# A change to a kernel

A Trainium2 kernel in Tile for eight cores. Each change is traced through the code before it is run; then its result is given, and at the end why.

## The inputs

From the reference program:

~~~python
D_MODEL = 1024
BATCH = 1
SEQ = 256
DEPTH = 2
ATT_HEADS = 8
ATT_KV_HEADS = 2
HEAD_DIM = 64
WINDOW = 128
ATT_BLOCK = 128
ATT_WIDTH = ATT_HEADS * HEAD_DIM
KV_WIDTH = ATT_KV_HEADS * HEAD_DIM
CONV_WIDTH = 512
CONV_K = 3
POOL_SIZES = (2, 4, 8, 16)
POOL_GROUP = 128
POOL_WIDTH = 512
SGU_GROUPS = 4
SGU_CHUNK = 128
SGU_WIDTH = 512
SGU_GROUP = SGU_WIDTH // SGU_GROUPS
N_BRANCH = 4
BRANCH_WIDTH = 512
IN_COLS = ATT_WIDTH + 2 * KV_WIDTH + 3 * CONV_WIDTH + POOL_WIDTH + 2 * SGU_WIDTH + N_BRANCH * D_MODEL
FFN_HIDDEN = 2816
N_EXPERTS = 8
TOP_K = 2
N_DENSE = (DEPTH + 1) // 2
N_MOE = DEPTH // 2
RMS_EPS = 1e-6
NEG_INF = -1e30
kernel_name = "hybrid_gated_multimixer_moe_trunk"
_drawn_inputs = setup_float32
def setup_float32(seed: int = 0) -> dict:
    key = jax.random.key(0)
    ks = jax.random.split(key, 24)
    nrm = lambda k, shape, scale: jax.random.normal(k, shape, jnp.float32) * scale
    gain = lambda k, shape: 1.0 + 0.05 * jax.random.normal(k, shape, jnp.float32)
    return {
        "x": nrm(ks[0], (BATCH, SEQ, D_MODEL), 1.0),
        "ln_mix_g": gain(ks[1], (DEPTH, D_MODEL)),
        "w_in": nrm(ks[2], (DEPTH, D_MODEL, IN_COLS), D_MODEL ** -0.5),
        "attn_sinks": nrm(ks[3], (DEPTH, ATT_HEADS), 1.0),
        "conv_w": nrm(ks[4], (DEPTH, CONV_K, CONV_WIDTH), CONV_K ** -0.5),
        "pool_w": nrm(ks[5], (DEPTH, len(POOL_SIZES), POOL_GROUP, POOL_GROUP), POOL_GROUP ** -0.5),
        "pool_scale": gain(ks[6], (DEPTH, POOL_WIDTH)),
        "sgu_w": nrm(ks[7], (DEPTH, SGU_GROUPS, SGU_CHUNK, SGU_CHUNK), SGU_CHUNK ** -0.5),
        "sgu_b": gain(ks[8], (DEPTH, SGU_GROUPS, SGU_CHUNK)),
        "w_branch": nrm(ks[9], (DEPTH, N_BRANCH, BRANCH_WIDTH, D_MODEL), BRANCH_WIDTH ** -0.5),
        "w_out": nrm(ks[10], (DEPTH, D_MODEL, D_MODEL), D_MODEL ** -0.5),
        "ln_ffn_g": gain(ks[11], (DEPTH, D_MODEL)),
        "dense_w_gate": nrm(ks[12], (N_DENSE, D_MODEL, FFN_HIDDEN), D_MODEL ** -0.5),
        "dense_w_up": nrm(ks[13], (N_DENSE, D_MODEL, FFN_HIDDEN), D_MODEL ** -0.5),
        "dense_w_down": nrm(ks[14], (N_DENSE, FFN_HIDDEN, D_MODEL), FFN_HIDDEN ** -0.5),
        "router_w": nrm(ks[15], (N_MOE, D_MODEL, N_EXPERTS), D_MODEL ** -0.5),
        "router_b": nrm(ks[16], (N_MOE, N_EXPERTS), 0.01),
        "moe_w_gate": nrm(ks[17], (N_MOE, N_EXPERTS, D_MODEL, FFN_HIDDEN), D_MODEL ** -0.5),
        "moe_w_up": nrm(ks[18], (N_MOE, N_EXPERTS, D_MODEL, FFN_HIDDEN), D_MODEL ** -0.5),
        "moe_w_down": nrm(ks[19], (N_MOE, N_EXPERTS, FFN_HIDDEN, D_MODEL), FFN_HIDDEN ** -0.5),
        "ln_final_g": gain(ks[20], (D_MODEL,)),
    }
def setup_float32(seed=0):
    import zlib
    import numpy as np
    out = dict(_drawn_inputs(seed))
    spreads = {}
    factors = {'attn_sinks': 2.871, 'router_b': 6.418}
    for name, (base, spread) in spreads.items():
        noise = np.random.default_rng([zlib.crc32(name.encode()), seed]).standard_normal(out[name].shape)
        drawn = base * np.exp(spread * noise) if base else spread * noise
        out[name] = __import__('jax').numpy.asarray(drawn.astype(out[name].dtype))
    for name, factor in factors.items():
        out[name] = (out[name] * factor).astype(out[name].dtype)
    return out
def setup_inputs():
    return {k: jnp.asarray(v).astype(jnp.bfloat16) for k, v in setup_float32(0).items()}
~~~

## The kernel

This version passes the check below. Parts that the changes do not touch are left out, as marked.

~~~python
import ml_dtypes
import numpy as np
import concourse.bass as bass
from concourse import mybir
F32 = mybir.dt.float32
BF = mybir.dt.bfloat16
F32R = mybir.dt.float32r
ALU = mybir.AluOpType
ACTF = mybir.ActivationFunctionType
AX = mybir.AxisListType
D = 1024
S = 256
IN_COLS = 7936
COL_Q, COL_K, COL_V, COL_C, COL_P, COL_U, COL_SV, COL_G = 0, 512, 640, 768, 2304, 2816, 3328, 3840
FH = 352
EH = 2816
NHT = 22
CAP = 96
EPS = 1e-6
ALL = ("core_a", "core_b", "hbm")
PAIR = ("core_a", "core_b")
def input_shard_spec():
    return {
        "attn_sinks": (None, ALL),
        "conv_w": (None, None, ALL),
        "pool_w": (None, PAIR, None, "hbm"),
        "pool_scale": (None, ALL),
        "sgu_w": (None, PAIR, None, None),
        "sgu_b": (None, PAIR, None),
        "w_branch": (None, "hbm", None, PAIR),
        "w_out": (None, None, ALL),
        "ln_ffn_g": (None, ALL),
        "dense_w_gate": (None, None, ALL),
        "dense_w_up": (None, None, ALL),
        "dense_w_down": (None, ALL, None),
        "moe_w_gate": (None, ALL, None, None),
        "moe_w_up": (None, ALL, None, None),
        "moe_w_down": (None, ALL, None, None),
    }
def _tables():
    p = np.arange(128)[:, None]
    f = np.arange(128)[None, :]
    ident = (p == f).astype(np.float32)
    neg = -1e30
    m_prev = np.where(f > p, 0.0, neg)
    m_cur = np.where(f <= p, 0.0, neg)
    tab = np.concatenate([ident, m_cur, m_prev], axis=1)
    bands = []
    t = np.arange(256)[None, :]
    s = np.arange(256)[:, None]
    for w in (2, 4, 8, 16):
        cnt = np.minimum(t + 1, w)
        m = ((s <= t) & (s > t - w)) / cnt - (s == t)
        bands.append(np.concatenate([m[:128, :128], m[:128, 128:], m[128:, 128:]], axis=1))
    bands = np.concatenate(bands, axis=1)
    sel = np.concatenate([np.broadcast_to(np.eye(8)[e][None, :], (128, 8)) for e in range(8)], axis=1)
    return (tab.astype(ml_dtypes.bfloat16), bands.astype(ml_dtypes.bfloat16),
            np.ascontiguousarray(sel, dtype=np.float32))
def kernel(tc, ins, outs):
    nc = tc.nc
    out = outs[0]
    pe, dve, act, pool_e, sp = nc.tensor, nc.vector, nc.scalar, nc.gpsimd, nc.sync
    pid = sp.partition_id()
    tab_np, bands_np, sel_np = _tables()
    tab_d = nc.inline_tensor(tab_np, name="tab_c")
    bands_d = nc.inline_tensor(bands_np, name="bands_c")
    sel_d = nc.inline_tensor(sel_np, name="sel_c")
    import contextlib
    es = contextlib.ExitStack()
    ET = mybir.EngineType
    with es:
        cst = es.enter_context(tc.sbuf_pool(name="cst", bufs=1))
        exch = es.enter_context(tc.sbuf_pool(name="exch", bufs=1))
        wts = es.enter_context(tc.sbuf_pool(name="wts", bufs=1))
        wk = es.enter_context(tc.sbuf_pool(name="wk", bufs=1))
        wk2 = es.enter_context(tc.sbuf_pool(name="wk2", bufs=2))
        ps = es.enter_context(tc.psum_pool(name="ps", bufs=1))
        cnt = [0]
        def T(pool, shape, dt=BF, name=None, tag=None, **kw):
            cnt[0] += 1
            nm = f"{name}_{cnt[0]}"
            return pool.tile(shape, dt, name=nm, tag=tag or nm, **kw)
        def mm(dt=F32, shape=None):
            return T(ps, shape or [128, 512], dt, name="mm", tag="mm", bufs=4)
        def sm(dt=F32, shape=None):
            return T(ps, shape or [128, 512], dt, name="sm", tag="sm", bufs=2)
        r_br = T(exch, [128, 8, 256], name="r_br")
        r_mg = T(exch, [128, 2, 8, 256], name="r_mg")
        r_x = T(exch, [128, 8, 256], name="r_x")
        r_st = T(exch, [128, 9, 2], F32, name="r_st")
        r_sf = T(exch, [128, 2, 9, 1], F32, name="r_sf")
        r_a2a = T(exch, [128, 8, 256], name="r_a2a")
        r_y = r_mg[:].rearrange("p i r f -> p (i r f)")[:, 0:1024].rearrange("p (r f) -> p r f", r=8)
        r_f = r_br[:].rearrange("p s t -> p (s t)").rearrange("p (b r d) -> p b r d", b=2, r=8)
        AG = dict(repeat="R p f -> S p R f")
        A2A = dict(rearrange="R p S f -> S p R f")
        NSEM = 24
        cc = es.enter_context(tc.collective(replica_groups=[list(range(8))],
                                            shared_outs=[r_br[:], r_mg[:], r_x[:], r_st[:], r_sf[:], r_a2a[:]], sems=NSEM))
        nsem = [0]
        es.enter_context(tc.manual_schedule(engines={ET.PE, ET.DVE, ET.Activation, ET.Pool, ET.SP}))
        def send(dst, src, kind):
            sem = cc.sems[nsem[0]]
            nsem[0] += 1
            n = cc.remote_dma_broadcast_einops(dst, src, remote_sem=sem, **kind)
            return sem, n, dst
        def land(tok):
            cc.wait_inc(tok[0], tok[1], acquire=[tok[2]])
        SYNC = mybir.DependencyInfo(mybir.DependencyClass.Sync, mybir.DependencyReason.DATA)
        def load(out_, in_, gate=None):
            i = sp.dma_start(out=out_, in_=in_)
            if gate is not None:
                tc.add_manual_dep(i.ins, gate.ins.name, SYNC, reason="load order")
        def mul(out_, a, b):
            return dve.tensor_tensor(out=out_, in0=a, in1=b, op=ALU.mult)
        XT = 45056 + 19 * 4096
        xin = T(wts, [128, 2, D], name="xin", offset=XT + 4096)
        load(xin[:, 0], ins["x"][0, 0:128])
        tab = T(cst, [128, 768], name="tab")
        ident, amask, upper, strict = tab[:, 0:128], tab[:, 128:512], tab[:, 512:640], tab[:, 640:768]
        act.dma_start(out=ident, in_=tab_d[:, 0:128])
        gmix = T(cst, [8, 128], name="gmix")
        act.dma_start(out=gmix[:], in_=ins["ln_mix_g"][0].rearrange("(k p) -> k p", p=128))
        load(xin[:, 1], ins["x"][0, 128:256])
        act.dma_start(out=tab[:, 128:384], in_=tab_d[:, 128:384])
        ones = T(cst, [128, 128], name="ones")
        dve.memset(ones[:], 1.0)
        onesf = T(cst, [128, 128], F32R, name="onesf")
        dve.memset(onesf[:].bitcast(F32), 1.0)
        identf = T(cst, [128, 128], F32, name="identf")
        mhalf = T(cst, [128, 2], F32, name="mhalf")
        pool_e.memset(mhalf[:], -0.5)
        pool_e.memset(r_st[:, 8], D * EPS)
        pool_e.memset(r_sf[:, :, 8], D * EPS)
        zpad = T(cst, [128, 258], name="zpad")
        pool_e.memset(zpad[:], 0.0)
        W_FFN = 24 * 1024 + 512
        WGU = 22 * 2048
        class MixW:
            pass
        def proj_tiles(w):
            w.w1 = T(wts, [128, 8, 384], name="w1", offset=0)
            w.w2 = T(wts, [128, 8, 256], name="w2", offset=6144)
        def rest_tiles(w):
            w.w3 = T(wts, [128, 8, 2, 256], name="w3", offset=10240)
            w.wb = T(wts, [128, 8, 256], name="wb", offset=18432)
            w.wo = T(wts, [128, 8, 128], name="wo", offset=22528)
        queue = []
        def put(total, emit, piece=2):
            queue.append([total, 0, emit, piece])
        def feed(n, gate=None):
            while n > 0 and queue:
                q = queue[0]
                m = min(max(n, 1), q[0] - q[1], q[3]) if q[3] else q[0]
                q[2](q[1], q[1] + m, gate)
                q[1] += m
                n -= m
                if q[1] == q[0]:
                    queue.pop(0)
        def load_proj(w, l):
            src = ins["w_in"][l].rearrange("(k p) c -> p k c", p=128)
            def cols(dst, off, n):
                put(2 * n // 64, lambda a, b, gate: load(dst, src[:, :, bass.ds(off, n)], gate), 0)
            cols(w.w1[:, :, 0:64], pid * 64 + COL_Q, 64)
            cols(w.w1[:, :, 64:128], pid * 64 + COL_C, 64)
            cols(w.w1[:, :, 128:192], (pid // 4) * 64 + COL_K, 64)
            cols(w.w1[:, :, 192:256], pid * 64 + (COL_C + 512), 64)
            cols(w.w1[:, :, 320:384], pid * 64 + (COL_C + 1024), 64)
            cols(w.w1[:, :, 256:320], pid * 64 + COL_U, 64)
            cols(w.w2[:, :, 0:64], (pid // 4) * 64 + COL_V, 64)
            cols(w.w2[:, :, 64:192], (pid // 2) * 128 + COL_P, 128)
            cols(w.w2[:, :, 192:256], pid * 64 + COL_SV, 64)
        def load_rest(w, l):
            src = ins["w_in"][l].rearrange("(k p) c -> p k c", p=128)
            for j in range(2):
                put(4, lambda a, b, g, j=j: load(
                    w.w3[:, 2 * a:2 * b, j, :],
                    src[:, 2 * a:2 * b, bass.ds((pid % 2) * 2048 + (pid // 2) * 256 + (COL_G + j * 1024), 256)], g), 4)
            for j in range(2):
                put(2, lambda a, b, g, j=j: load(w.wb[64 * j:64 * j + 64],
                                                 ins["w_branch"][l, j].rearrange("(r p) c -> p r c", p=64), g), 0)
            put(2, lambda a, b, g: load(w.wo[:].rearrange("p (q i) c -> p q (i c)", i=2),
                                        ins["w_out"][l].rearrange("(q p i) c -> p q (i c)", q=4, i=2), g), 0)
        mw0 = MixW()
        proj_tiles(mw0)
        rest_tiles(mw0)
        load_proj(mw0, 0)
        feed(8)
        snk = T(cst, [128, 2], name="snk")
        sp.dma_start(out=snk[:], in_=ins["attn_sinks"].rearrange("l h -> h l").broadcast_to([128, 2]),
                     allow_slow_non_contiguous=True)
        feed(4)
        convw = T(cst, [128, 2, 3], name="convw")
        sp.dma_start(out=convw[64:128], in_=ins["conv_w"].rearrange("l j c -> c l j"),
                     allow_slow_non_contiguous=True)
        feed(8)
        bands = T(cst, [128, 384], name="bands")
        sp.dma_start(out=bands[:], in_=bands_d[:, bass.ds((pid // 2) * 384, 384)])
        sgw = T(cst, [128, 2, 128], name="sgw")
        sp.dma_start(out=sgw[:], in_=ins["sgu_w"].rearrange("l g t s -> t (l g) s"))
        sgb = T(cst, [1, 2, 128], name="sgb")
        sp.dma_start(out=sgb[:], in_=ins["sgu_b"].rearrange("l g t -> g l t"))
        plw = T(cst, [128, 2, 64], name="plw")
        sp.dma_start(out=plw[:], in_=ins["pool_w"].rearrange("l g c d -> c (l g) d"))
        pls = T(cst, [64, 2], name="pls")
        sp.dma_start(out=pls[:], in_=ins["pool_scale"].rearrange("l c -> c l"), allow_slow_non_contiguous=True)
        load_rest(mw0, 0)
        feed(8)
        ppid = pool_e.partition_id()
        xown = T(cst, [128, 2, 128], name="xown")
        gow = T(cst, [128, 4], name="gow")
        sel = T(cst, [128, 8], F32, name="sel")
        rw = T(cst, [128, 8, 8], name="rw")
        rwk = T(wts, [8, 128, 8], name="rwk", offset=XT + 8192)
        rb = T(cst, [128, 8], name="rb")
        gfin = T(cst, [128, 128], name="gfin")
        iota = T(cst, [128, 8], F32, name="iota")
        def router_params(gate):
            load(sel[:], sel_d[:, bass.ds(pid * 8, 8)], gate)
            load(rwk[:], ins["router_w"][0].rearrange("(k p) e -> k p e", p=128), gate)
            load(rb[:], ins["router_b"].broadcast_to([128, 8]), gate)
            load(gfin[:], ins["ln_final_g"][None, :][:, bass.ds(pid * 128, 128)].broadcast_to([128, 128]), gate)
        feed(6)
        sp.dma_start(out=gow[:, 0:2], in_=ins["ln_ffn_g"].rearrange("l p -> p l"), allow_slow_non_contiguous=True)
        sp.dma_start(out=gow[:, 2:3], in_=ins["ln_mix_g"][1:2].rearrange("l p -> p l")[bass.ds(pid * 128, 128)],
                     allow_slow_non_contiguous=True)
        negid = T(cst, [128, 128], name="negid")
        iotm = T(cst, [128, 256], F32, name="iotm")
        scrap = T(ps, [128, 512], F32, name="scrap", tag="scrap")
        warmsrc = xin[:, 1, 0:512]
        def warm(n):
            for _ in range(n):
                pe.matmul(scrap[:], lhsT=ident, rhs=warmsrc, start=True, stop=True)
        gmixf = T(cst, [128, 8], F32, name="gmixf")
        tpg = sm(BF, [128, 1024])
        pe.transpose(tpg[:, 0:8], gmix[:], tab[0:8, 0:8])
        dve.tensor_copy(gmixf[:], tpg[:, 0:8])
        dve.tensor_copy(identf[:], ident)
        ssq = T(cst, [128, 2], F32, name="ssq")
        x0g = T(wts, [128, 8, 256], name="x0g", offset=XT + 8192)
        for b in range(2):
            junk = T(wts, [128, D], name="junk", offset=XT + b * 2048)
            act.activation(junk[:], xin[:, b], ACTF.Square, accum_out=ssq[:, b:b + 1])
        def rms_pow(out_, v):
            pool_e.tensor_tensor(out=out_, in0=v, in1=mhalf[:, 0:v.shape[1]], op=ALU.pow)
        def make_rstd(v):
            r = T(wk2, [128, 2], F32, name="rstd", tag="rstd")
            rms_pow(r[:], v)
            r32 = T(wk2, [128, 2], F32, name="r32", tag="r32")
            pool_e.tensor_scalar(out=r32[:], in0=r[:], scalar1=D ** 0.5, scalar2=None, op0=ALU.mult)
            return r, r32
        for k in range(0, 8, 2):
            tp = mm(BF, [128, 1024])
            for kk in range(2):
                for b in range(2):
                    pe.transpose(tp[:, kk * 256 + b * 128:kk * 256 + b * 128 + 128],
                                 xin[:, b, (k + kk) * 128:(k + kk + 1) * 128], ident)
            for kk in range(2):
                if kk:
                    act.activation(x0g[:, k + kk], tp[:, kk * 256:kk * 256 + 256], ACTF.Copy,
                                   scale=gmixf[:, k + kk:k + kk + 1])
                else:
# ... lines 263 to 267 left out
        def make_rbc(r):
            p = sm()
            for b in range(2):
                dgr = T(wk2, [128, 128], F32R, name="dgr", tag="dgr")
                dve.tensor_scalar(out=dgr[:], in0=identf, scalar1=r[:, b:b + 1], scalar2=D ** 0.5, op0=ALU.mult,
                                  op1=ALU.mult)
                pe.matmul(p[:, b * 128:b * 128 + 128], lhsT=onesf, rhs=dgr[:], start=True, stop=True)
            bc = T(wk2, [128, 256], F32, name="rbc", tag="rbc")
            act.copy(bc[:], p[:, 0:256])
            return bc
        def ssq_landed():
            s_ = T(wk2, [128, 2], F32, name="ssx", tag="ssx")
            dve.tensor_reduce(out=s_[:], in_=r_st[:].rearrange("p r b -> p b r"), axis=AX.X, op=ALU.add)
            return s_
        xres = T(cst, [128, 256], F32, name="xres")
        xresg = T(cst, [128, 256], F32, name="xresg")
        gowf = T(cst, [128, 4], F32, name="gowf")
        hgow = T(cst, [128, 4], F32, name="hgow")
        snkn = T(cst, [128, 2], F32, name="snkn")
        snkf = T(cst, [128, 2], F32, name="snkf")
        plsf = T(cst, [64, 2], F32, name="plsf")
        rbf = T(cst, [128, 8], F32, name="rbf")
        cvf = T(cst, [128, 2, 3], F32, name="cvf")
        diag = []
        wsT = []
        def softmax_consts():
            dve.tensor_copy(snkf[:], snk[:])
            dve.tensor_scalar(out=snkn[:], in0=snk[:], scalar1=-1.0, scalar2=None, op0=ALU.mult)
        def conv_consts():
            dve.tensor_copy(cvf[64:128], convw[64:128])
            for l in range(2):
                dg = T(cst, [128, 3, 64], name="cdiag")
                for j in range(3):
                    pool_e.tensor_scalar(out=dg[64:128, j], in0=tab[64:128, 64:128], scalar1=cvf[64:128, l, j:j + 1],
                                         scalar2=None, op0=ALU.mult)
                diag.append(dg)
        def sgu_consts():
            tp_ = sm(BF, [128, 1024])
            for l in range(2):
                pe.transpose(tp_[:, l * 128:128 + l * 128], sgw[:, l], ident)
            for l in range(2):
                w = T(cst, [128, 128], name="wsT")
                mul(w[:], tp_[:, l * 128:128 + l * 128], upper)
                wsT.append(w)
        pool_e.tensor_copy(xown[:], xin[:, :, bass.ds(ppid * 128, 128)])
        def residual_consts():
            tp_ = sm(BF, [128, 1024])
            for b in range(2):
                pe.transpose(tp_[:, b * 128:b * 128 + 128], xown[:, b], ident)
            dve.tensor_copy(gowf[:, 0:3], gow[:, 0:3])
            dve.tensor_scalar(out=hgow[:, 0:3], in0=gow[:, 0:3], scalar1=0.5, scalar2=None, op0=ALU.mult)
            dve.tensor_copy(xres[:], tp_[:, 0:256])
            dve.tensor_scalar(out=xresg[:], in0=xres[:], scalar1=gowf[:, 0:1], scalar2=None, op0=ALU.mult)
        def router_consts():
            dve.tensor_copy(rbf[:], rb[:])
            dve.tensor_scalar(out=gfin[:], in0=gfin[:], scalar1=D ** 0.5, scalar2=None, op0=ALU.mult)
            dve.tensor_scalar(out=negid[:], in0=ident, scalar1=-1024.0, scalar2=None, op0=ALU.mult)
            pool_e.iota(iotm[:], [[1, 256]], base=-1024, channel_multiplier=0, allow_small_or_imprecise_dtypes=True)
            pool_e.iota(iota[:], [[1, 8]], base=0, channel_multiplier=0, allow_small_or_imprecise_dtypes=True)
        def send_stats(sqsrc):
            warm(4)
            sq = T(wk, [128, 256], name="sq", tag="sq")
            act.activation(sq[:], sqsrc, ACTF.Square)
            p = sm()
            for b in range(2):
                gate = pe.matmul(p[:, b:b + 1], lhsT=sq[:, b * 128:b * 128 + 128], rhs=ones[:, 0:1], start=True,
                                 stop=True)
            warm(4)
            st = T(wk, [128, 2], F32, name="st", tag="st")
            dve.tensor_copy(st[:], p[:, 0:2])
            return send(r_st[:, 0:8], st[:], AG), gate
        def mixer(l, xg, tok, w, first_consts, loads):
            def proj(i):
                p = mm()
                for k in range(8):
                    pe.matmul(p[:, 0:256], lhsT=w.w1[:, k, i * 128:i * 128 + 128], rhs=xg[:, k, :],
                              start=(k == 0), stop=(k == 7))
                return p
            def vproj(b):
                p = mm()
                for k in range(8):
                    pe.matmul(p[:, 0:256], lhsT=xg[:, k, b * 128:b * 128 + 128], rhs=w.w2[:, k, :],
                              start=(k == 0), stop=(k == 7))
                return p
            if tok is None:
                rstd, r32 = rstd0
                warm(3)
                rbc = make_rbc(rstd)
                dve.tensor_copy(tab[:, 384:512], tab[:, 128:256])
                dve.tensor_scalar(out=strict, in0=tab[:, 256:384], scalar1=0.0, scalar2=None, op0=ALU.is_equal)
                dve.tensor_tensor(out=upper, in0=strict, in1=ident, op=ALU.add)
                softmax_consts()
                p1 = proj(0)
                p2 = proj(1)
            else:
                land(tok[0])
                land(tok[1])
                rstd, r32 = make_rstd(ssq_landed()[:])
                p1 = proj(0)
# ... lines 367 to 376 left out
            def gates_mm(j, i, p):
                for k in range(8):
                    pe.matmul(p[:, i * 256:i * 256 + 256],
                              lhsT=w.w3[:, k, j].rearrange("p (c i) -> p i c", i=2)[:, i],
                              rhs=xg[:, k, :], start=(k == 0), stop=(k == 7))
            def gates_act(j, p):
                g = gall[:, j]
                for i in range(2):
                    mul(g[:, i], p[:, i * 256:i * 256 + 256], rbc[:])
                act.activation(th[:, j], g, ACTF.Tanh, scale=0.5)
            mul(t1[:], p1[:, 0:256], rbc[:])
            mul(t2[:], p2[:, 0:256], rbc[:])
            if tok is None:
                conv_consts()
            p3 = proj(2)
            sc = sm()
            pe.matmul(sc[:, 0:384], lhsT=ident, rhs=amask, start=True, stop=False)
            pe.matmul(sc[:, 0:128], lhsT=t1[0:64, 0:128], rhs=t2[0:64, 0:128], start=False, stop=False)
            pe.matmul(sc[:, 128:384], lhsT=t1[0:64, 128:256], rhs=t2[0:64, 0:256], start=False, stop=True)
            mul(t3[:], p3[:, 0:256], rbc[:])
            pool_e.tensor_tensor(out=zpad[64:128, 2:258], in0=t2[64:128], in1=t3[64:128], op=ALU.mult)
            mx = T(wk2, [128, 2], F32, name="mx", tag="mx")
            dve.reduce_max(out=mx[:, 0:1], in_=sc[:, 0:128], axis=AX.X)
            dve.reduce_max(out=mx[:, 1:2], in_=sc[:, 128:384], axis=AX.X)
            nm = T(wk2, [128, 2], F32, name="nm", tag="nm")
            dve.tensor_scalar(out=nm[:], in0=mx[:], scalar1=-0.125, scalar2=snkn[:, l:l + 1], op0=ALU.mult, op1=ALU.min)
            pr = T(wk, [128, 384], name="pr", tag="pr")
            sums = T(wk2, [128, 2], F32, name="sums", tag="sums")
            se = T(wk2, [128, 2], F32, name="se", tag="se")
            act.activation(pr[:, 0:128], sc[:, 0:128], ACTF.Exp, bias=nm[:, 0:1], scale=0.125, accum_out=sums[:, 0:1])
            act.activation(pr[:, 128:384], sc[:, 128:384], ACTF.Exp, bias=nm[:, 1:2], scale=0.125,
                           accum_out=sums[:, 1:2])
            act.activation(se[:], nm[:], ACTF.Exp, bias=snkf[:, l:l + 1], scale=1.0)
            pv0 = vproj(0)
            pv1 = vproj(1)
            dve.tensor_scalar(out=vps[:, 0], in0=pv0[:, 0:256], scalar1=r32[:, 0:1], scalar2=None, op0=ALU.mult)
            act.activation(vps[:, 1], pv1[:, 0:256], ACTF.Copy, scale=r32[:, 1:2])
            pg0 = T(ps, [128, 512], F32, name="pg0", tag="y0")
            if tok is not None:
                gates_mm(0, 0, pg0)
            dve.tensor_tensor(out=sums[:], in0=sums[:], in1=se[:], op=ALU.add)
            dve.reciprocal(out=sums[:], in_=sums[:])
            prn = T(wk, [128, 384], name="prn", tag="prn")
            dve.tensor_scalar(out=prn[:, 0:128], in0=pr[:, 0:128], scalar1=sums[:, 0:1], scalar2=None, op0=ALU.mult)
            dve.tensor_scalar(out=prn[:, 128:384], in0=pr[:, 128:384], scalar1=sums[:, 1:2], scalar2=None,
                              op0=ALU.mult)
            if tok is None:
                dve.tensor_copy(plsf[:], pls[:])
            cp = mm()
            for j in range(3):
                pe.matmul(cp[64:128, 0:256], lhsT=diag[l][64:128, j], rhs=zpad[64:128, j:j + 256],
                          start=(j == 0), stop=(j == 2))
            mul(ybr[64:128, 0, 0], cp[64:128, 0:256], t1[64:128])
            pool_e.tensor_copy(ybr[64:128, 1:4, 0], ybr[64:128, 0:1, 0].broadcast_to([64, 3, 256]))
            tpp = sm(BF, [128, 1024])
            for i in range(3):
                pe.transpose(tpp[:, i * 128:i * 128 + 128], prn[:, i * 128:i * 128 + 128], ident)
            pT = T(wk, [128, 384], name="pT", tag="pT")
            dve.tensor_copy(pT[:], tpp[:, 0:384])
            pp = mm()
            pe.matmul(pp[:, 0:128], lhsT=vps[:, 0, 64:192], rhs=bands[:, 0:128], start=True, stop=True)
            pe.matmul(pp[:, 128:256], lhsT=vps[:, 0, 64:192], rhs=bands[:, 128:256], start=True, stop=False)
            pe.matmul(pp[:, 128:256], lhsT=vps[:, 1, 64:192], rhs=bands[:, 256:384], start=False, stop=True)
            pl = T(wk, [128, 256], name="pl", tag="pl")
            act.copy(pl[:], pp[:, 0:256])
            if tok is None:
                sgu_consts()
            sg = mm()
            pe.matmul(sg[0:64, 0:256].rearrange("p (b t) -> p b t", b=2), lhsT=ones[0:1, 0:64],
                      rhs=sgb[0:1, l, None, :].broadcast_to([1, 2, 128]), start=True, stop=False)
            for b in range(2):
                pe.matmul(sg[0:64, b * 128:b * 128 + 128], lhsT=vps[:, b, 192:256], rhs=wsT[l][:], start=False,
                          stop=(b == 1))
            mul(ybr[64:128, 0, 1], sg[0:64, 0:256], t3[0:64])
            o = sm()
            pe.matmul(o[0:64, 0:128], lhsT=vps[:, 0, 0:64], rhs=pT[:, 0:128], start=True, stop=True)
            pe.matmul(o[0:64, 128:256], lhsT=vps[:, 0, 0:64], rhs=pT[:, 128:256], start=True, stop=False)
            pe.matmul(o[0:64, 128:256], lhsT=vps[:, 1, 0:64], rhs=pT[:, 256:384], start=False, stop=True)
            pq = mm()
            pe.matmul(pq[0:64, 0:256], lhsT=plw[:, l], rhs=pl[:], start=True, stop=True)
            act.copy(ybr[0:64, 0, 0], o[0:64, 0:256])
            pool_e.tensor_copy(ybr[64:128, 1:4, 1], ybr[64:128, 0:1, 1].broadcast_to([64, 3, 256]))
            dve.tensor_scalar(out=ybr[0:64, 0, 1], in0=pq[0:64, 0:256], scalar1=plsf[:, l:l + 1], scalar2=None,
                              op0=ALU.mult)
            act.copy(ybr[0:64, 1:4, 0], ybr[0:64, 0:1, 0].broadcast_to([64, 3, 256]))
            last = dve.tensor_copy(ybr[0:64, 1:4, 1], ybr[0:64, 0:1, 1].broadcast_to([64, 3, 256]))
            tm = []
# ... lines 464 to 467 left out
            feed(loads[0], last)
            if tok is None:
                gates_mm(0, 0, pg0)
            gates_mm(0, 1, pg0)
            gates_act(0, pg0)
            pg1 = mm()
            for i in range(2):
                gates_mm(1, i, pg1)
            gates_act(1, pg1)
            if tok is None:
                residual_consts()
            land(tb)
            for i in range(2):
                ups = [mm(), mm()]
                for r in range(8):
                    for j in range(2):
# ... lines 484 to 494 left out
            feed(loads[1], last)
            p = mm()
            for i in range(2):
                land(tm[i])
                for r in range(8):
                    pe.matmul(p[:, 0:256], lhsT=w.wo[:, 2 * (r // 2) + i], rhs=r_mg[:, i, r],
                              start=(i == 0 and r == 0), stop=(i == 1 and r == 7))
            return p
        def new_x(src, gcol, nextg):
            xs = T(wk, [128, 256], name="xs", tag="xs")
            dve.scalar_tensor_tensor(out=xs[:], in0=src, scalar=hgow[:, gcol:gcol + 1], in1=xresg[:],
                                            op0=ALU.mult, op1=ALU.add)
            tx = send(r_x[:], xs[:], AG)
            dve.scalar_tensor_tensor(out=xres[:], in0=src, scalar=0.5, in1=xres[:], op0=ALU.mult, op1=ALU.add)
            ts, gate = send_stats(xres[:])
            if nextg is not None:
                dve.tensor_scalar(out=xresg[:], in0=xres[:], scalar1=gowf[:, nextg:nextg + 1], scalar2=None,
                                  op0=ALU.mult)
            return xs, tx, ts, gate
        wfg = T(wts, [128, 8, FH], name="wfg", offset=W_FFN)
        wfu = T(wts, [128, 8, FH], name="wfu", offset=W_FFN + 5632)
        wfd = T(wts, [128, 3, D], name="wfd", offset=W_FFN + 11264)
        for wf, nm in ((wfg, "dense_w_gate"), (wfu, "dense_w_up")):
            put(4, lambda a, b, g, wf=wf, nm=nm: load(
                wf[:, 2 * a:2 * b], ins[nm][0].rearrange("(k p) c -> p k c", p=128)[:, 2 * a:2 * b], g))
        for h in range(3):
            n = 128 if h < 2 else 96
            put(2, lambda a, b, g, h=h, n=n: load(wfd[0:n, h], ins["dense_w_down"][0, h * 128:h * 128 + n], g), 0)
        ORDER = [6, 7, 8, 9, 10, 0, 1, 2, 3, 4, 5]
        wgu, wdn = {}, {}
        def load_gu(c, q):
            t = T(wts, [128, 8, 256], name="wgu", offset=WGU + (c * 2 + q) * 4096)
            wgu[c, q] = t
            src = ins[("moe_w_gate", "moe_w_up")[q]][0, 0].rearrange("(k p) c -> p k c", p=128)
            put(4, lambda a, b, g: load(t[:, 2 * a:2 * b], src[:, 2 * a:2 * b, c * 256:c * 256 + 256], g))
        def load_dn(c):
            t = T(wts, [128, 2, D], name="wdn", offset=c * 4096)
            wdn[c] = t
            src = ins["moe_w_down"][0, 0, c * 256:c * 256 + 256].rearrange("(k p) c -> p k c", p=128)
            if c == ORDER[-1]:
                for o, w in ((0, 512), (512, 256), (768, 256)):
                    put(w // 256, lambda a, b, g, o=o, w=w: load(t[:, :, o:o + w], src[:, :, o:o + w], g), 0)
            else:
                for h in range(2):
                    put(2, lambda a, b, g, h=h: load(t[:, h], src[:, h], g), 0)
        mw1 = MixW()
        p = mixer(0, x0g, None, mw0, True, (8, 5))
        xs, tx, ts, gate = new_x(p[:, 0:256], 0, 2)
        rest_tiles(mw1)
# ... lines 544 to 552 left out
        rstd, _ = make_rstd(ssq_landed()[:])
        warmsrc = tab[:, 128:640]
        act_t = []
        rbc = None
        dacc = [T(ps, [128, 512], F32, name="dacc", tag="y0"), scrap, None, None]
        def ffn_down(h):
            n = 128 if h < 2 else 96
            for j in range(8):
                pe.matmul(dacc[j // 2][:, (j % 2) * 256:(j % 2) * 256 + 256],
                          lhsT=wfd[0:n, h, j * 128:j * 128 + 128], rhs=act_t[h][0:n], start=(h == 0 and j % 2 == 0),
                          stop=(h == 2 and j % 2 == 1))
        for h in range(3):
            n = 128 if h < 2 else 96
            pgu = mm()
            pg, pu = pgu[0:n, 0:256], pgu[0:n, 256:512]
            for dst, wf in ((pg, wfg), (pu, wfu)):
                for k in range(8):
                    pe.matmul(dst, lhsT=wf[:, k, h * 128:h * 128 + n], rhs=r_x[:, k], start=(k == 0), stop=(k == 7))
            if rbc is None:
                rbc = make_rbc(rstd)
            gs = T(wk2, [128, 256], F32, name="gs", tag="gs")
            mul(gs[0:n], pg, rbc[0:n])
            tt = T(wk2, [128, 256], F32, name="tt", tag="mt")
            act.activation(tt[0:n], gs[0:n], ACTF.Tanh, scale=0.5)
            us = T(wk2, [128, 256], F32, name="us", tag="g")
            mul(us[0:n], pu, rbc[0:n])
            dve.scalar_tensor_tensor(out=tt[0:n], in0=tt[0:n], scalar=1.0, in1=gs[0:n], op0=ALU.add, op1=ALU.mult)
            a = T(wk, [128, 256], name="a", tag=f"act{h}")
            mul(a[0:n], tt[0:n], us[0:n])
            act_t.append(a)
        dacc[2:4] = [sm(), sm()]
        for h in range(3):
            ffn_down(h)
        snd = T(wts, [128, 8, 256], name="snd", offset=XT + 4096)
        for j in range(4):
            d_ = snd[:, 2 * j:2 * j + 2].rearrange("p j t -> p (j t)")
            if j % 2:
                gate = act.copy(d_, dacc[j][:])
            else:
                dve.tensor_copy(d_, dacc[j][:])
        ta = send(r_a2a[:], snd[:], A2A)
        warm(6)
        tq = mm(BF, [128, 1024])
        for e in range(8):
            pe.transpose(tq[:, e * 8:e * 8 + 8], rwk[:, :, e], tab[0:8, 0:8])
        act.activation(rw[:], tq[:, 0:64].rearrange("p (e k) -> p k e", e=8), ACTF.Copy, scale=D ** 0.5)
        warm(2)
        load_gu(9, 1)
# ... lines 601 to 611 left out
        land(ta)
        p = mm()
        for r in range(8):
            pe.matmul(p[:, 0:256], lhsT=ident, rhs=r_a2a[:, r], start=(r == 0), stop=(r == 7))
        xs, tx, ts, gate = new_x(p[:, 0:256], 2, 1)
        feed(28, gate)
# ... lines 618 to 633 left out
        xrt = T(wk, [128, 2, 128], F32, name="xrt")
        tpx = sm()
        for b in range(2):
            pe.transpose(tpx[:, b * 128:b * 128 + 128], xres[:, b * 128:b * 128 + 128], identf)
        dve.tensor_copy(xrt[:].rearrange("p b d -> p (b d)"), tpx[:, 0:256])
        land(tx)
        lgp = sm()
        for b in range(2):
            for k in range(8):
# ... lines 643 to 647 left out
        for b in range(2):
            tp_ = mm(BF, [128, 1024])
            for k in range(8):
                pe.transpose(tp_[:, k * 128:k * 128 + 128], r_x[:, k, b * 128:b * 128 + 128], ident)
            act.activation(hn[:, b].rearrange("p k d -> p (k d)"), tp_[:], ACTF.Copy, scale=r32[:, b:b + 1])
        lg = T(wk, [128, 2, 8], F32, name="lg")
        m8 = T(wk, [128, 2, 8], F32, name="m8")
# ... lines 655 to 665 left out
        dve.tensor_tensor(out=oh[:], in0=iota[:, None, None, :].broadcast_to([128, 2, 2, 8]),
                          in1=ix[:, :, 0:2, None].broadcast_to([128, 2, 2, 8]), op=ALU.is_equal)
        dve.tensor_tensor(out=msk[:], in0=oh[:, :, 0], in1=oh[:, :, 1], op=ALU.add)
        pos = sm()
        pe.matmul(pos[:, 0:8], lhsT=negid[:], rhs=msk[:, 0], start=True, stop=False)
        pe.matmul(pos[:, 0:8], lhsT=strict, rhs=msk[:, 0], start=False, stop=True)
# ... lines 672 to 686 left out
        def pick(c0, n, pb):
            for b in range(2):
                dve.tensor_scalar(out=pb[:, b, 0:n], in0=iotm[:, c0:c0 + n], scalar1=po[:, b:b + 1], scalar2=None,
                                  op0=ALU.is_equal)
        def gather_rows(n, pb, hg):
            for k0 in (0, 4):
                q = mm()
                for k in range(4):
                    for b in range(2):
                        pe.matmul(q[:, k * n:k * n + n], lhsT=hn[:, b, k0 + k], rhs=pb[:, b, 0:n], start=(b == 0),
                                  stop=(b == 1))
                dst = hg[:, k0:k0 + 4, 0:n]
                if k0:
                    act.copy(dst, q[:, 0:4 * n].rearrange("p (k n) -> p k n", k=4))
                else:
                    dve.tensor_copy(dst, q[:, 0:4 * n].rearrange("p (k n) -> p k n", k=4))
# ... lines 703 to 716 left out
        def moe_pass(c0, n, hg, ry, last):
# ... lines 718 to 721 left out
            def scatter_weights(b):
                for e in range(8):
                    dve.tensor_scalar(out=pws[:, b, e, 0:n], in0=it, scalar1=posm[:, b, e:e + 1],
                                      scalar2=cmb[:, b, e:e + 1], op0=ALU.is_equal, op1=ALU.mult)
            def scatter_t(b):
                tq = sm(BF, [128, 1024])
                for e in range(8):
                    pe.transpose(tq[0:n, e * 128:e * 128 + 128], pws[:, b, e, 0:n], ident)
                act.copy(pwT[0:n, b].rearrange("p e t -> p (e t)"), tq[0:n, :])
            pend = None
            nd = 0
            NT = 2 * len(sum(groups[:4], []))
            spans = [(0, 512), (512, 256), (768, 256)]
            y = []
            def turn():
                ysb = T(wk, [128, 8, CAP], name="ysb", tag="ybr")
                y.extend([sm(), sm(), mm()])
                for j in range(2):
                    d_ = ysb[:, 4 * j:4 * j + 4, 0:n]
                    s_ = yt[j][:, 0:4 * n].rearrange("p (k n) -> p k n", k=4)
                    if j:
                        act.copy(d_, s_)
                    else:
                        dve.tensor_copy(d_, s_)
                return ysb
            def turn_mm(ysb):
                for t, (o, w) in zip(y, spans):
                    for i, j in enumerate(range(o // 128, (o + w) // 128)):
                        pe.matmul(t[0:n, i * 128:i * 128 + 128], lhsT=ysb[:, j, 0:n], rhs=ident, start=(i == 0),
                                  stop=False)
            def direct(hts, aa, done=None):
                def one(t, o, w, i, c, h):
                    pe.matmul(t[0:n, 0:w], lhsT=aa[:, i * n:i * n + n], rhs=wdn[c][:, h, o:o + w],
                              start=False, stop=(done is not None and i == len(hts) - 1))
# ... lines 756 to 764 left out
            def hot(k):
                h_ = mm()
                for _ in range(k):
                    pe.matmul(h_[:], lhsT=ident, rhs=warmsrc, start=True, stop=True)
            def down(hts, aa):
                nonlocal nd
                for i, (c, h) in enumerate(hts):
                    for j in range(8):
                        pe.matmul(yt[j // 4][:, (j % 4) * n:(j % 4) * n + n], lhsT=wdn[c][:, h, j * 128:j * 128 + 128],
                                  rhs=aa[:, i * n:i * n + n], start=(nd == 0 and j % 4 == 0),
                                  stop=(nd == NT - 1 and j % 4 == 3))
                    nd += 1
# ... lines 777 to 805 left out
            def done(t, o, w):
                if o == 512:
                    dve.tensor_copy(ysf[:, o:o + w], t[0:n, 0:w])
                else:
                    act.copy(ysf[:, o:o + w], t[0:n, 0:w])
# ... lines 811 to 831 left out
        def final_send(b):
            fst = T(wk2, [128, 1], F32, name="fst", tag="fst")
            jk = T(wk2, [128, 128], F32, name="jk", tag="g")
            act.activation(jk[:], xrt[:, b], ACTF.Square, accum_out=fst[:])
            fs = T(wk2, [128, 128], name="fs", tag="fs")
            mul(fs[:], xrt[:, b], gfin[:])
            return send(r_sf[:, b, 0:8], fst[:], AG), send(r_f[:, b], fs[:], AG)
# ... lines 839 to 869 left out
~~~

## The check

Each version is built for the chip and then run in the instruction-level simulator with its race detector on. The run must end, and the outputs must be finite and agree with the reference within bounds. A version can fail by a data race, a semaphore race, a deadlock, NaN or inf, wrong values, a read of memory that it has not written, or a refusal by the build. The simulator fills memory that was never written with NaN and refuses most reads of bytes that still belong to an earlier tile. Tile gives a tile its slot at its first write; tiles of one tag take their slots in the order in which the code first writes them, while other ready work may be reordered; a deadlock over slots is found when the kernel is built.

## Change 1, to the kernel above

~~~diff
--- before.py
+++ after.py
@@ -38,13 +38,6 @@
         "moe_w_down": (None, ALL, None, None),
     }
 def _tables():
-    p = np.arange(128)[:, None]
-    f = np.arange(128)[None, :]
-    ident = (p == f).astype(np.float32)
-    neg = -1e30
-    m_prev = np.where(f > p, 0.0, neg)
-    m_cur = np.where(f <= p, 0.0, neg)
-    tab = np.concatenate([ident, m_cur, m_prev], axis=1)
     bands = []
     t = np.arange(256)[None, :]
     s = np.arange(256)[:, None]
@@ -54,15 +47,13 @@
         bands.append(np.concatenate([m[:128, :128], m[:128, 128:], m[128:, 128:]], axis=1))
     bands = np.concatenate(bands, axis=1)
     sel = np.concatenate([np.broadcast_to(np.eye(8)[e][None, :], (128, 8)) for e in range(8)], axis=1)
-    return (tab.astype(ml_dtypes.bfloat16), bands.astype(ml_dtypes.bfloat16),
-            np.ascontiguousarray(sel, dtype=np.float32))
+    return (bands.astype(ml_dtypes.bfloat16), np.ascontiguousarray(sel, dtype=np.float32))
 def kernel(tc, ins, outs):
     nc = tc.nc
     out = outs[0]
     pe, dve, act, pool_e, sp = nc.tensor, nc.vector, nc.scalar, nc.gpsimd, nc.sync
     pid = sp.partition_id()
-    tab_np, bands_np, sel_np = _tables()
-    tab_d = nc.inline_tensor(tab_np, name="tab_c")
+    bands_np, sel_np = _tables()
     bands_d = nc.inline_tensor(bands_np, name="bands_c")
     sel_d = nc.inline_tensor(sel_np, name="sel_c")
     import contextlib
@@ -95,6 +86,22 @@
         AG = dict(repeat="R p f -> S p R f")
         A2A = dict(rearrange="R p S f -> S p R f")
         NSEM = 24
+        tab = T(cst, [128, 768], name="tab")
+        ident, amask, upper, strict = tab[:, 0:128], tab[:, 128:512], tab[:, 512:640], tab[:, 640:768]
+        ones = T(cst, [128, 128], name="ones")
+        dve.memset(ones[:], 1.0)
+        sml = T(cst, [24, 128], name="sml")
+        dve.memset(sml[:], 0.0)
+        onesf = T(cst, [128, 128], F32R, name="onesf")
+        dve.memset(onesf[:].bitcast(F32), 1.0)
+        zero = T(cst, [128, 128], name="zero")
+        dve.memset(zero[:], 0.0)
+        def tri(out_, in_, step, op, fill):
+            pool_e.affine_select(out=out_, in_=in_, pattern=[[step, 128]], compare_op=op, fill=fill, base=0,
+                                 channel_multiplier=-step)
+        tri(ident, ones[:], 1, ALU.is_equal, 0.0)
+        tri(tab[:, 128:256], zero[:], -1, ALU.is_ge, -1e30)
+        tri(tab[:, 256:384], zero[:], 1, ALU.is_gt, -1e30)
         cc = es.enter_context(tc.collective(replica_groups=[list(range(8))],
                                             shared_outs=[r_br[:], r_mg[:], r_x[:], r_st[:], r_sf[:], r_a2a[:]], sems=NSEM))
         nsem = [0]
@@ -116,17 +123,8 @@
         XT = 45056 + 19 * 4096
         xin = T(wts, [128, 2, D], name="xin", offset=XT + 4096)
         load(xin[:, 0], ins["x"][0, 0:128])
-        tab = T(cst, [128, 768], name="tab")
-        ident, amask, upper, strict = tab[:, 0:128], tab[:, 128:512], tab[:, 512:640], tab[:, 640:768]
-        act.dma_start(out=ident, in_=tab_d[:, 0:128])
-        gmix = T(cst, [8, 128], name="gmix")
-        act.dma_start(out=gmix[:], in_=ins["ln_mix_g"][0].rearrange("(k p) -> k p", p=128))
+        act.dma_start(out=sml[0:8], in_=ins["ln_mix_g"][0].rearrange("(k p) -> k p", p=128))
         load(xin[:, 1], ins["x"][0, 128:256])
-        act.dma_start(out=tab[:, 128:384], in_=tab_d[:, 128:384])
-        ones = T(cst, [128, 128], name="ones")
-        dve.memset(ones[:], 1.0)
-        onesf = T(cst, [128, 128], F32R, name="onesf")
-        dve.memset(onesf[:].bitcast(F32), 1.0)
         identf = T(cst, [128, 128], F32, name="identf")
         mhalf = T(cst, [128, 2], F32, name="mhalf")
         pool_e.memset(mhalf[:], -0.5)
@@ -190,25 +188,24 @@
         sp.dma_start(out=snk[:], in_=ins["attn_sinks"].rearrange("l h -> h l").broadcast_to([128, 2]),
                      allow_slow_non_contiguous=True)
         feed(4)
-        convw = T(cst, [128, 2, 3], name="convw")
-        sp.dma_start(out=convw[64:128], in_=ins["conv_w"].rearrange("l j c -> c l j"),
-                     allow_slow_non_contiguous=True)
+        sp.dma_start(out=sml[8:14, 64:128], in_=ins["conv_w"].rearrange("l j c -> (l j) c"))
+        sp.dma_start(out=sml[14:16, 0:64], in_=ins["pool_scale"][:, :])
+        sp.dma_start(out=sml[16:18], in_=ins["ln_ffn_g"][:, :])
+        sp.dma_start(out=sml[18:19], in_=ins["ln_mix_g"][1:2, bass.ds(pid * 128, 128)])
         feed(8)
         bands = T(cst, [128, 384], name="bands")
         sp.dma_start(out=bands[:], in_=bands_d[:, bass.ds((pid // 2) * 384, 384)])
         sgw = T(cst, [128, 2, 128], name="sgw")
-        sp.dma_start(out=sgw[:], in_=ins["sgu_w"].rearrange("l g t s -> t (l g) s"))
+        sp.dma_start(out=sgw[:].rearrange("p u s -> p (u s)"),
+                     in_=ins["sgu_w"].rearrange("l g (t u) s -> (l g t) (u s)", u=2))
         sgb = T(cst, [1, 2, 128], name="sgb")
         sp.dma_start(out=sgb[:], in_=ins["sgu_b"].rearrange("l g t -> g l t"))
         plw = T(cst, [128, 2, 64], name="plw")
         sp.dma_start(out=plw[:], in_=ins["pool_w"].rearrange("l g c d -> c (l g) d"))
-        pls = T(cst, [64, 2], name="pls")
-        sp.dma_start(out=pls[:], in_=ins["pool_scale"].rearrange("l c -> c l"), allow_slow_non_contiguous=True)
         load_rest(mw0, 0)
         feed(8)
         ppid = pool_e.partition_id()
         xown = T(cst, [128, 2, 128], name="xown")
-        gow = T(cst, [128, 4], name="gow")
         sel = T(cst, [128, 8], F32, name="sel")
         rw = T(cst, [128, 8, 8], name="rw")
         rwk = T(wts, [8, 128, 8], name="rwk", offset=XT + 8192)
@@ -221,9 +218,6 @@
             load(rb[:], ins["router_b"].broadcast_to([128, 8]), gate)
             load(gfin[:], ins["ln_final_g"][None, :][:, bass.ds(pid * 128, 128)].broadcast_to([128, 128]), gate)
         feed(6)
-        sp.dma_start(out=gow[:, 0:2], in_=ins["ln_ffn_g"].rearrange("l p -> p l"), allow_slow_non_contiguous=True)
-        sp.dma_start(out=gow[:, 2:3], in_=ins["ln_mix_g"][1:2].rearrange("l p -> p l")[bass.ds(pid * 128, 128)],
-                     allow_slow_non_contiguous=True)
         negid = T(cst, [128, 128], name="negid")
         iotm = T(cst, [128, 256], F32, name="iotm")
         scrap = T(ps, [128, 512], F32, name="scrap", tag="scrap")
@@ -233,7 +227,7 @@
                 pe.matmul(scrap[:], lhsT=ident, rhs=warmsrc, start=True, stop=True)
         gmixf = T(cst, [128, 8], F32, name="gmixf")
         tpg = sm(BF, [128, 1024])
-        pe.transpose(tpg[:, 0:8], gmix[:], tab[0:8, 0:8])
+        pe.transpose(tpg[:, 0:8], sml[0:8], tab[0:8, 0:8])
         dve.tensor_copy(gmixf[:], tpg[:, 0:8])
         dve.tensor_copy(identf[:], ident)
         ssq = T(cst, [128, 2], F32, name="ssq")
@@ -294,7 +288,11 @@
             dve.tensor_copy(snkf[:], snk[:])
             dve.tensor_scalar(out=snkn[:], in0=snk[:], scalar1=-1.0, scalar2=None, op0=ALU.mult)
         def conv_consts():
-            dve.tensor_copy(cvf[64:128], convw[64:128])
+            tp_ = sm(BF, [128, 1024])
+            pe.transpose(tp_[:, 0:24], sml[:], tab[0:24, 0:24])
+            dve.tensor_copy(cvf[64:128].rearrange("p l j -> p (l j)"), tp_[64:128, 8:14])
+            dve.tensor_copy(plsf[:], tp_[0:64, 14:16])
+            dve.tensor_copy(gowf[:, 0:3], tp_[:, 16:19])
             for l in range(2):
                 dg = T(cst, [128, 3, 64], name="cdiag")
                 for j in range(3):
@@ -302,20 +300,21 @@
                                          scalar2=None, op0=ALU.mult)
                 diag.append(dg)
         def sgu_consts():
-            tp_ = sm(BF, [128, 1024])
             for l in range(2):
-                pe.transpose(tp_[:, l * 128:128 + l * 128], sgw[:, l], ident)
-            for l in range(2):
+                tp_ = mm(BF, [128, 1024])
+                a = 64 * l
+                for u in range(2):
+                    pe.transpose(tp_[:, u * 64:u * 64 + 64], sgw[a:a + 64, u], tab[a:a + 64, a:a + 64])
                 w = T(cst, [128, 128], name="wsT")
-                mul(w[:], tp_[:, l * 128:128 + l * 128], upper)
+                mul(w[:].rearrange("p (t u) -> p u t", u=2), tp_[:, 0:128].rearrange("p (u t) -> p u t", u=2),
+                    upper.rearrange("p (t u) -> p u t", u=2))
                 wsT.append(w)
         pool_e.tensor_copy(xown[:], xin[:, :, bass.ds(ppid * 128, 128)])
         def residual_consts():
             tp_ = sm(BF, [128, 1024])
             for b in range(2):
                 pe.transpose(tp_[:, b * 128:b * 128 + 128], xown[:, b], ident)
-            dve.tensor_copy(gowf[:, 0:3], gow[:, 0:3])
-            dve.tensor_scalar(out=hgow[:, 0:3], in0=gow[:, 0:3], scalar1=0.5, scalar2=None, op0=ALU.mult)
+            dve.tensor_scalar(out=hgow[:, 0:3], in0=gowf[:, 0:3], scalar1=0.5, scalar2=None, op0=ALU.mult)
             dve.tensor_copy(xres[:], tp_[:, 0:256])
             dve.tensor_scalar(out=xresg[:], in0=xres[:], scalar1=gowf[:, 0:1], scalar2=None, op0=ALU.mult)
         def router_consts():
@@ -420,8 +419,6 @@
             dve.tensor_scalar(out=prn[:, 0:128], in0=pr[:, 0:128], scalar1=sums[:, 0:1], scalar2=None, op0=ALU.mult)
             dve.tensor_scalar(out=prn[:, 128:384], in0=pr[:, 128:384], scalar1=sums[:, 1:2], scalar2=None,
                               op0=ALU.mult)
-            if tok is None:
-                dve.tensor_copy(plsf[:], pls[:])
             cp = mm()
             for j in range(3):
                 pe.matmul(cp[64:128, 0:256], lhsT=diag[l][64:128, j], rhs=zpad[64:128, j:j + 256],
~~~

### Trace

1. Diff, in order.
 - `_tables` loses the ident/mask table; `tab_d` goes.
 - Before `tc.collective`: `tab`, `ones`, `onesf` move up. New are `sml` [24,128] bf16, `zero` [128,128] bf16, three Pool `affine_select` calls into `tab[:, 0:384]`.
 - The ACT queue loses two `tab` DMAs; `gmix` becomes `sml[0:8]`.
 - SP: `convw`, `pls`, `gow` loads become `sml` rows 8:14, 14:16, 16:18, 18:19; `sgw` gets a new layout.
 - `tpg` transpose reads `sml[0:8]`.
 - `conv_consts`: new `sm` tile, a 24-row transpose, copies into `cvf`, `plsf`, `gowf`.
 - `sgu_consts`: one `sm` tile becomes two `mm` tiles, four 64-row transposes, strided `mul`.
 - `residual_consts` loses the `gowf` copy, and `mixer` loses the `plsf` copy.

2. Mask values. `tri` passes `pattern=[[step, 128]]` and `channel_multiplier=-step`, so the tested value is step*(f - p).
 - `tri(ident, ones[:], 1, ALU.is_equal, 0.0)`: at p=0, f=0 the value is 0, so 1.0 is kept; at p=5, f=6 it is 1, so 0.0. That is the identity.
 - Step -1 with `is_ge`: p - f >= 0 keeps zero, else -1e30. This equals `np.where(f <= p, 0.0, neg)`. At p=127 every column is kept.
 - Step 1 with `is_gt`: f > p keeps zero, which is `m_prev`. At p=127 all are filled, as before.
 The column order ident, m_cur, m_prev matches the old concatenation. `strict` then tests `tab[:, 256:384]` for 0.0 and gives f > p; `upper` adds the identity, and `tab[:, 384:512]` still copies m_cur. The values are the same. The operands are SBUF, as Pool needs. Whether `affine_select` takes these compare ops is not stated by the Trainium skill; a small residue remains.

3. Does Pool read `ones` or `zero` before the DVE memset? Both memsets are written earlier under the same tile names, so Tile's tracking adds a cross-engine wait. The three selects write disjoint columns 0:128, 128:256, 256:384. The Trainium skill warns that consecutive Pool instructions do not order the eight cores; here no select reads another's output. Later `dg` reads `tab[64:128, 64:128]` on Pool partition by partition, so each core reads what it wrote itself. Closed.

4. Do the moved instructions disturb the collective? They touch only `cst` tiles; `shared_outs` lists `r_br` to `r_a2a`. The `r_st` and `r_sf` memsets remain after the collective. The moved instructions sit ahead of `manual_schedule`, so they may be reordered among themselves, but only within the tracked dependences. No semaphore of `cc.sems` is touched, so the NSEM count of 24 is unaffected.

5. `sml` coverage. `dve.memset(sml[:], 0.0)` writes 24 x 128. DMAs then write rows 0:8 full, 8:14 columns 64:128, 14:16 columns 0:64, 16:18 full, 18:19 full. Left at zero: rows 8:14 columns 0:64, rows 14:16 columns 64:128, rows 19:24. Does the transpose of all 24 rows meet NaN? No byte is unwritten. The DMAs overwrite memset bytes, a tracked WAW, so ACT and SP wait for the memset.

6. Shapes of the sources. `conv_w` is sharded 512/8 = 64 columns, so `"l j c -> (l j) c"` is 6 x 64, fitting `sml[8:14, 64:128]`. `pool_scale` is 2 x 64. `ln_ffn_g` is 2 x 128. `ln_mix_g` is unsharded, so `[1:2, ds(pid*128,128)]` is 1 x 128; at pid 7 it ends at 1024. All last dims are contiguous, so dropping `allow_slow_non_contiguous` is consistent.

7. Reading `sml` back. `pe.transpose(tp_[:, 0:24], sml[:], tab[0:24, 0:24])` has K=24, output [128,24] bf16, unit step and even count, which meets the aligned-pair condition in the Trainium skill's PSUM page. Column 8 + 3l + j carries conv tap (l, j) on partitions 64:128, matching `cvf` flattened as (l j). Columns 14:16 on partitions 0:64 give `plsf`; 16:19 give ffn gain 0, ffn gain 1 and next mix gain, the former `gow` order. Each copy has one PSUM input and an SBUF fp32 output. `gowf[:, 3]` stays unwritten, but the printed reads use 0:3 or columns 0 to 2.

8. Are the new names written before use? `conv_consts` runs after `mul(t2...)`, ahead of `cp` (through `diag`), the `plsf` scalar in `ybr[0:64, 0, 1]`, and `residual_consts`' `hgow`. `cvf`, `plsf` and `gowf` are created before the `def`. No printed line reads `gow`, `convw`, `pls` or `gmix` any more. Closed by program order and tracked RAW.

9. Could the early `tpg` transpose wait for ever on the `sml` DMAs? If overlap were taken coarsely, PE would wait for SP's four loads; those are issued between `feed` calls with no gate, so nothing on SP there waits for PE. No cycle.

10. `sm` slots (2). First layer order: `make_rbc`'s p, the new `tp_`, `sc`, `tpp`, `o`. `sc` takes p's slot, freed by `act.copy(bc...)` emitted earlier. `tpp` takes `tp_`'s, freed by the three DVE copies, emitted before `reduce_max`. `o` takes `sc`'s, freed by reduces and Exps. Each release precedes its claimant in program order and needs nothing later. Closed.

11. `mm` slots (4). Order: `pv0`, `pv1`, `cp`, `pp`, the two new tiles, `sg`, `pq`. The new tiles reuse `pv0` and `pv1`, whose readers into `vps` are emitted far earlier and must finish before `pp` anyway. `sg` takes `cp`'s bank, released by the DVE `mul` into `ybr`; `pq` takes `pp`'s, released by `act.copy(pl...)`, and `pq` needs `pl` as its operand regardless. No deadlock.

12. `sgw` layout. `"l g (t u) s -> (l g t) (u s)"` with u=2 gives partition 64l + t and free 128u + s; g is 1 by the PAIR shard, so 128 partitions and 256 elements match. `sgw[64:128, u]` holds rows 2t+u of layer 1. The identity `tab[64:128, 64:128]` has ones where p = f, a correct 64 x 64 identity starting on the same partition 64 as the data.

13. Row tiles. Layer 0 uses rows 0:64, layer 1 rows 64:128. The Trainium skill warns that two row tiles writing one bank collide. Do they share one? `tp_ = mm(BF, [128, 1024])` is inside the loop, 2048 B each, so each row tile has its own bank. The two u writes of one layer share a row tile, where matmuls run in order. The old single-tile form would have been the hazard; this one closes it.

14. Values of `wsT`. `tp_[s, 64u + t']` = W[2t'+u, s]. The `mul` writes w[s, 2t'+u] times `upper[s, 2t'+u]`. For u=1, t'=3: PSUM column 67, w column 7, upper column 7. At the end u=1, t'=63: columns 127, 127, 127. All 128 columns are written. Only one input is PSUM; output is SBUF, so the narrow-write rule does not apply.

15. Space. `sml` replaces `gmix` at 256 B per partition; `zero` adds 256 B; three tiny tiles go. Growth is small; no sum is needed.

16. Weighing. No fault was found. The riskiest new access is the 64-row transposes on two row tiles, closed by the per-layer `mm()` tile; next is the 24-row read of `sml`, closed by its full memset. What remains is builder acceptance of the select. The forecast is a pass.

Verdict before the run: it passes the check (chance of passing: 88 in 100).

### Result

The version passed the check.

## Why change 1 passed

A near version failed with a data race:

~~~text
concourse.bass_interp.WorkerRaceCondition: Worker process crashed during simulation: 1 (exit code 1), 2 (exit code 1), 3 (exit code 1), 4 (exit code 1), 5 (exit code 1), 6 (exit code 1), 7 (exit code 1), 8 (exit code 1)
[cut]
~~~

From that version to this one:

~~~diff
--- before.py
+++ after.py
@@ -301,12 +301,11 @@
                 diag.append(dg)
         def sgu_consts():
-            tp_ = sm(BF, [128, 1024])
-            for i in range(4):
-                a = 64 * (i // 2)
-                pe.transpose(tp_[:, i * 64:i * 64 + 64], sgw[a:a + 64, i % 2], tab[a:a + 64, a:a + 64])
             for l in range(2):
+                tp_ = mm(BF, [128, 1024])
+                a = 64 * l
+                for u in range(2):
+                    pe.transpose(tp_[:, u * 64:u * 64 + 64], sgw[a:a + 64, u], tab[a:a + 64, a:a + 64])
                 w = T(cst, [128, 128], name="wsT")
-                mul(w[:].rearrange("p (t u) -> p u t", u=2),
-                    tp_[:, l * 128:128 + l * 128].rearrange("p (u t) -> p u t", u=2),
+                mul(w[:].rearrange("p (t u) -> p u t", u=2), tp_[:, 0:128].rearrange("p (u t) -> p u t", u=2),
                     upper.rearrange("p (t u) -> p u t", u=2))
                 wsT.append(w)
~~~

The easiest place to break was `sgu_consts`. With the new `sgw` layout, layer 0 is transposed from `sgw[0:64, u]` and layer 1 from `sgw[64:128, u]`. These are two different row tiles of the TensorE array.

The Trainium skill's PSUM page says that different row tiles may not access one PSUM bank at the same time, and that software must keep them apart. The queue's program order does not do so.

The near version took one `sm(BF, [128, 1024])` tile, exactly one 2 KiB bank. It wrote four 64-column transposes there, `i` 0 and 1 from rows 0:64 and `i` 2 and 3 from rows 64:128. Its run crashed in all eight workers with `WorkerRaceCondition`. The printed part names no pair, but only this function differs, so the pair is likely transposes `i` 1 and 2 or their neighbours.

The passing version calls `tp_ = mm(BF, [128, 1024])` inside `for l in range(2)`. Each row tile gets its own bank, and the two `u` writes of one layer share a row tile. The strided `mul` still puts row `2t+u` in column `2t+u`, so the values are unchanged.

On a chip. No chip run of this version is shown, and a pass in the simulator leaves that open.

The trace in hindsight. The forecast was right, and step 13 decided it: one bank per layer's row tile.

Step 3 is false in "each core reads what it wrote itself". Cores count from the operand's start partition: for partitions 64 to 79 the select, starting at 0, uses core 4, while `dg`, starting at 64, uses core 0. What orders them is a chain: the `sml` transpose reads `tab[0:24, 0:24]`, DVE copies its result to `cvf`, and `dg` takes `cvf` as scalar.

Step 13 is false in "The old single-tile form would have been the hazard" if it means the kernel before the change: that transposed `sgw[:, l]` with `ident`, all 128 rows. The near version was the hazard.

The pass settles step 2's doubt: the build takes these compare ops. Step 4's remark on reordering was a guess.

To carry over. When full-height TensorE transposes are split into ones that start at different partition rows, check that no two row tiles write one PSUM bank with only queue order between them. Separate columns of one tile are not enough.
